# A change to a kernel

A Trainium2 kernel in Tile. Each change is traced through the code before it is run; then its result is given, and at the end why.

## The inputs

From the reference program:

~~~python
D_MODEL = 2048
BATCH = 1
SEQ = 512
DEPTH = 1
CHUNK = 64
MEM_TOKENS = 256
NORM_EPS = 1e-6
GDN_HEAD_DIM = 128
GDN_WIDTH = D_MODEL // 2
GDN_HEADS = GDN_WIDTH // GDN_HEAD_DIM
GDN_CONV = 4
GDN_COLS = 4 * GDN_WIDTH + 2 * GDN_HEADS
RWKV_HEAD_DIM = 64
RWKV_WIDTH = D_MODEL - GDN_WIDTH
RWKV_HEADS = RWKV_WIDTH // RWKV_HEAD_DIM
RWKV_DECAY_RANK = 64
RWKV_AAA_RANK = 64
RWKV_GATE_RANK = 160
RWKV_GN_EPS = 64e-5
RWKV_COLS = 3 * RWKV_WIDTH + RWKV_DECAY_RANK + RWKV_AAA_RANK + RWKV_GATE_RANK
IN_PROJ_COLS = GDN_COLS + RWKV_COLS
XA_HEADS = 4
XA_HEAD_DIM = D_MODEL // XA_HEADS
D_FF = 4 * D_MODEL
kernel_name = "hybrid_gdn_rwkv7_xattn_block"
~~~

The reference program's inputs, by name, type and shape:

~~~text
x: float32 [1, 512, 2048]
mem: float32 [1, 256, 2048]
norm_mix: float32 [1, 2048]
w_in: float32 [1, 2048, 7472]
gdn_conv_w: float32 [1, 4, 3072]
gdn_A_log: float32 [1, 8]
gdn_dt_bias: float32 [1, 8]
gdn_norm_w: float32 [1, 128]
rwkv_mu: float32 [1, 3360]
rwkv_w0: float32 [1, 1024]
rwkv_w2: float32 [1, 64, 1024]
rwkv_a0: float32 [1, 1024]
rwkv_a2: float32 [1, 64, 1024]
rwkv_g2: float32 [1, 160, 1024]
rwkv_k_k: float32 [1, 1024]
rwkv_k_a: float32 [1, 1024]
rwkv_r_k: float32 [1, 16, 64]
rwkv_ln_w: float32 [1, 1024]
rwkv_ln_b: float32 [1, 1024]
w_out: float32 [1, 2048, 2048]
norm_xattn: float32 [1, 2048]
norm_mem: float32 [1, 2048]
xattn_wq: float32 [1, 2048, 2048]
xattn_wk: float32 [1, 2048, 2048]
xattn_wv: float32 [1, 2048, 2048]
xattn_wo: float32 [1, 2048, 2048]
norm_mlp: float32 [1, 2048]
mlp_w_up: float32 [1, 2048, 8192]
mlp_w_down: float32 [1, 8192, 2048]
norm_final: float32 [2048]
~~~

## The kernel

This version passes the check below. Parts that the changes do not touch are left out, as marked.

~~~python
import math
from contextlib import ExitStack
import numpy as np
import concourse.bass as bass
import concourse.tile as tile
from concourse import mybir
F32 = mybir.dt.float32
F32R = mybir.dt.float32r
AF = mybir.ActivationFunctionType
ALU = mybir.AluOpType
AX = mybir.AxisListType
PSUM = bass.MemoryType.PSUM
DRAM = bass.MemoryType.DRAM
P = 128
T = 512
M = 256
KD = 16
# ... lines 18 to 59 left out
def build(tc, I, out):
    nc = tc.nc
    V, S, GP, PE = nc.vector, nc.scalar, nc.gpsimd, nc.tensor
    es = ExitStack()
    pc = es.enter_context(tc.tile_pool(name="pc", bufs=1))
    pd = es.enter_context(tc.tile_pool(name="pd", bufs=1, space=DRAM))
    ps = es.enter_context(tc.tile_pool(name="ps", bufs=1, space=PSUM))
    pw = es.enter_context(tc.tile_pool(name="pw", bufs=1))
    pa = es.enter_context(tc.tile_pool(name="pa", bufs=1))
    pq_cm = tc.tile_pool(name="pq", bufs=1)
    pq = pq_cm.__enter__()
    prm = pc.tile([P, NPRM], F32, name="prm")
    nc.sync.dma_start(prm, I["prm"])
    NC0 = 256
    cst0 = pc.tile([P, NC0], F32, name="cst0")
    cst = pq.tile([P, NCST - NC0], F32, name="cst")
    def K(name):
        o, w = CST[name]
        return cst0[:, o:o + w] if o < NC0 else cst[:, o - NC0:o - NC0 + w]
    def col(name, i=0):
        o, w = PRM[name]
        return prm[:, o + i:o + i + 1]
    def cols(name):
        o, w = PRM[name]
        return prm[:, o:o + w]
    ident, ones = K("ident"), K("ones")
    def cbias(v, nm):
        t = pc.tile([P, 1], F32, name=f"cb_{nm}")
        V.memset(t, float(v))
        return t
    b_eps6 = cbias(1e-6, "e6")
    b_gn = cbias(64e-5, "gn")
    b_one = cbias(1.0, "one")
# ... lines 93 to 100 stand in the diff
    def split(src, hi, lo, gain=None):
        if gain is None:
            S.copy(hi, src)
            V.tensor_tensor(out=lo, in0=src, in1=hi.bitcast(F32), op=ALU.subtract)
        else:
            S.activation(hi, src, AF.Copy, scale=gain)
            V.scalar_tensor_tensor(out=lo, in0=src, scalar=gain, in1=hi.bitcast(F32),
                                   op0=ALU.mult, op1=ALU.subtract)
    NWR, NWS, NY = 3, 2, 4
    wcnt, scnt = [0], [0]
    def wraw():
        wcnt[0] += 1
        return tile_of(pw, [P, 1024], F32, "wraw", f"wraw{wcnt[0]}", NWR)
    def wsplit():
        scnt[0] += 1
        return (tile_of(pw, [P, 1024], F32R, "whi", f"whi_{scnt[0]}", NWS),
                tile_of(pw, [P, 1024], F32R, "wlo", f"wlo_{scnt[0]}", NWS))
    def wload(src):
        raw = wraw()
        nc.sync.dma_start(raw if len(src.shape) == 2 else raw.rearrange("p (a b) -> p a b", b=P), src)
        hi, lo = wsplit()
        split(raw, hi, lo)
        return hi, lo
    def gemm(pt, wsrc, nk, hi, lo):
        for h in range(nk // 8):
            wh, wl = wload(wsrc[:, h * 1024:(h + 1) * 1024] if nk > 8 else wsrc)
            for kk in range(8):
                k = h * 8 + kk
                sl = slice(kk * P, (kk + 1) * P)
                mm(pt, wh[:, sl], hi[k], start=(k == 0), stop=False)
                mm(pt, wh[:, sl], lo[k], start=False, stop=False)
                mm(pt, wl[:, sl], hi[k], start=False, stop=(k == nk - 1))
    clock = dict.fromkeys(("PE", "DVE", "ACT", "POOL", "SP"), 0.0)
# ... lines 134 to 136 left out
    def tile_of(pool, shape, dt, tag, nm, bufs):
        t = pool.tile(shape, dt, tag=tag, name=nm, bufs=bufs)
# ... lines 139 to 147 left out
    class Lane:
        def __init__(self, eng, key, wait=0.0, margin=0.0):
            self.eng, self.key, self.slack = eng, key, (wait, margin)
        def __getattr__(self, nm):
            def op(*a, **k):
                aps = [x for x in list(a) + [k[n] for n in sorted(k) if n != "out"] if isinstance(x, bass.AP)]
                out = k["out"] if "out" in k else aps.pop(0)
                return self.key, nm, getattr(self.eng, nm), a, k, out, aps, self.slack
            return op
    SL, SM = Lane(nc.sync, "SP", wait=6000.0), Lane(nc.sync, "SP", margin=2500.0)
    DV, AC, GS, TE, SY = (Lane(e, k) for e, k in ((V, "DVE"), (S, "ACT"), (GP, "POOL"), (PE, "PE"), (nc.sync, "SP")))
    def cost(op):
        eng, nm, _, a, k, out, ins, _ = op
        n = out.free_size()
        if eng == "PE":
            l = ins[0]
            if l.dtype == F32R:
                return n * 0.417 + (13.3 if state["shape"] is None else 120.0)
            sh = (l.partition_size(), l.free_size())
            sw = 0 if state["shape"] == sh or sh == (128, 128) else 100
            if nm == "transpose":
                return sw + (110 if sh[0] > 64 else 40)
            if sh == (64, 64):
                return sw + (32 if op[5].tensor.name[:2] in ("ri", "gi", "pa", "pv", "pu", "pw", "pk", "po", "pp") else 59)
# ... lines 172 to 174 left out
        if eng == "DVE":
            if nm == "memset":
                return 60 + 0.3 * n
            if nm == "tensor_scalar":
                return 210 + 0.45 * n
            if nm == "tensor_tensor_scan":
                return 90 + 2.2 * n
            return 190 + 1.05 * n if nm == "scalar_tensor_tensor" else 154 + 1.05 * n
# ... lines 183 to 186 left out
        if eng == "POOL":
            return 116 + 0.75 * n if nm == "memset" else 235 + 2.3 * n
        return 100.0
    def start(op):
        eng, out = op[0], where(op[5])
        t = clock[eng]
        for b, log in [(where(i), landed) for i in op[6]] + [(out, landed), (out, seen)]:
            x, by = log.get(b, (0.0, eng))
            if eng == "SP" and by == "DMA" and b == out and log is landed:
# ... lines 196 to 198 left out
    def issue(op):
        eng, nm, f, a, k, out, ins, slack = op
# ... lines 201 to 211 left out
        if eng == "PE":
# ... lines 213 to 222 left out
    def chain(gen, rank, done=None):
        chains.append([gen, rank, done, None, None])
    def after(*ev):
        return lambda: ev in events
    def run():
        while chains:
            best = None
            for c in list(chains):
                while c[3] is None:
                    if c[4] is not None:
# ... lines 233 to 237 left out
                    except StopIteration:
                        chains.remove(c)
                        if c[2] is not None:
# ... lines 241 to 244 left out
                    else:
                        c[3] = r if isinstance(r, list) else [r]
                if c[3] is None:
                    continue
                t = max(start(o) for o in c[3])
                key = (t + (0 if c[3][0][0] == "PE" else 150 * c[1]), c[1])
                if best is None or key < best[0]:
                    best = (key, c)
            if best is None:
                assert not chains or any(c[4] is None or c[4]() for c in chains), "stuck"
# ... lines 255 to 259 left out
    def rsq_(o, x, scale, eps, bias=None):
        yield AC.activation(o, x, AF.Ln, bias=eps, scale=scale)
        if bias is None:
# ... lines 263 to 265 left out
    def split_(src, hi, lo, gain=None):
        if gain is None:
            yield AC.copy(hi, src)
            yield DV.tensor_tensor(out=lo, in0=src, in1=hi.bitcast(F32), op=ALU.subtract)
        else:
            yield AC.activation(hi, src, AF.Copy, scale=gain)
            yield DV.scalar_tensor_tensor(out=lo, in0=src, scalar=gain, in1=hi.bitcast(F32),
                                          op0=ALU.mult, op1=ALU.subtract)
    lock = []
    def sums_(pt, which, sq):
        yield lambda: not lock
        lock.append(pt)
        hi, lo = (tile_of(pm, [P, 512], F32R, t, f"{t}_{pt.tensor.name}", 1) for t in ("sumh", "suml"))
        yield from split_(sq, hi, lo)
        yield TE.matmul(pt, which, lo, start=True, stop=False)
        yield TE.matmul(pt, which, hi, start=False, stop=True)
        lock.pop()
    def act_tile(nm, dt=F32R):
        return tile_of(pa, [P, 512], dt, "act", nm, 32)
# ... lines 285 to 291 left out
    def tl(tag, w=512, bufs=1, shape=None):
        cnt[0] += 1
        return tile_of(pm, shape or [P, w], F32, tag, f"{tag}_{cnt[0]}", bufs)
# ... lines 295 to 299 left out
    mem4 = [I["memT"][:, k4 * 4:k4 * 4 + 4, :] for k4 in range(4)]
    NSQ = (50, 51, 52, 53)
    wq = [("w", I["w_in"][n][:, h * 1024:(h + 1) * 1024]) for h in range(2) for n in range(2)]
    for n in range(2, NIN):
        wq += [("s", mem4[j]) for j in range(4) if n == NSQ[j]]
        wq += [("w", I["w_in"][n][:, h * 1024:(h + 1) * 1024]) for h in range(2)]
    kpo = [(0, 0), (1, 0), (0, 1), (1, 1)] + [(n, h) for n in range(2, KD) for h in range(2)]
    hk = [("w", I["wk"][n][:, h * 1024:(h + 1) * 1024]) for n, h in kpo]
    wq += [("m", m) for m in mem4[:3]] + hk[:1] + [("m", mem4[3])] + hk[1:]
    wq += [("w", I["wqT"][n][:, g * 1024:(g + 1) * 1024]) for n in range(KD) for g in range(2)]
    NKP, NKQ = 2 * NIN, 2 * NIN + 2 * KD
    raws, halves, used, whole, piece = {}, {}, set(), set(), {}
# ... lines 312 to 320 left out
    def loader():
        w = nm = 0
        for i, (kind, _) in enumerate(wq):
            yield lambda: i in raws
            if kind == "w":
                if w in (2, 3):
                    hi, lo = (tile_of(pm, [P, 1024], F32R, t, f"w{t}", 1) for t in ("BK", "AR", "GA", "GB")[2 * w - 4:2 * w - 2])
                else:
                    prev = w - 4 if w in (4, 5) else w - NWS
                    if prev >= 0:
                        yield lambda: prev in used
# ... lines 332 to 340 left out
            else:
                yield from (memory if kind == "m" else squares)(nm % 4, raws[i])
                nm += 1
# ... lines 344 to 347 left out
    def consts():
        yield lambda: len(xr) == KD
        yield SY.dma_start(cst0, I["cst"][:, 0:NC0])
        yield SY.dma_start(cst, I["cst"][:, NC0:])
# ... lines 352 to 360 left out
    def half(i):
# ... lines 362 to 366 left out
    def xload(k):
        xr[k] = tl(("gq", "gk", "gv", "gz", "gkn", "gqn", "gEs", "gEG", "gqd", "gAq", "gkt", "tA", "E2", "k", "kp", "Kt")[k])
        return SY.dma_start(xr[k], I["xT"][:, k, :])
    def xin():
        for k in range(KD):
            hi, lo = act_tile(f"xhi{k}"), act_tile(f"xlo{k}")
            yield from split_(xr[k], hi, lo, col("norm_mix", k))
            xhi.append(hi)
            xlo.append(lo)
            if k + XA < KD:
                yield xload(k + XA)
    def xsum():
        yield AC.activation(rstd[:, 0:1], b_one, AF.Ln)
        for k in range(KD):
            yield lambda: len(xhi) > k
            if k == 0:
                yield AC.activation(acc, xr[k], AF.Square)
            else:
                sq = short()
                yield AC.activation(sq, xr[k], AF.Square)
                yield DV.tensor_tensor(out=acc, in0=acc, in1=sq, op=ALU.add)
        yield after("consts")
        pt = psb("pss", "scr", 1)
        yield TE.matmul(pt, ones, acc, start=True, stop=True)
# ... lines 391 to 415 left out
    def gemm_(pts, his, los, first, nk=KD, left=None):
        w = len(pts)
        for h in range(nk // 8):
            for j in range(w):
                yield half(first + h * w + j)
            for kk in range(8):
                k = h * 8 + kk
                sl = slice(kk * P, (kk + 1) * P)
# ... lines 424 to 436 left out
    def projections():
# ... lines 438 to 451 left out
            pt = psb(f"py{n}", "mm", 2)
# ... lines 453 to 456 left out
        for i, (n, h) in enumerate(kpo):
            if h == 0:
                yield after("kp", n - 2) if n >= 2 else after("py", NIN - 1)
                kpt[n] = psb(f"kp{n}", "mm", 2)
# ... lines 461 to 463 left out
            for k in range(8 * h, 8 * h + 8):
                yield lambda: len(mhl) > k
                sl = slice(k % 8 * P, k % 8 * P + P)
# ... lines 467 to 475 left out
        for i in range(2 * KD):
# ... lines 477 to 480 left out
            pts = [psb(f"kq{n}_{g}_{hh}", ("mm", "mg")[hh], 2) for hh in range(2)]
            for hh, pt in enumerate(pts):
                for d in range(4):
                    k = g * 8 + hh * 4 + d
                    sl = slice((hh * 4 + d) * P, (hh * 4 + d + 1) * P)
# ... lines 486 to 507 left out
        for hh, pt in enumerate(pts):
# ... lines 509 to 573 left out
        pt = psb("prt", "scg", 1)
# ... lines 575 to 580 left out
    TAU = [0] * 4 + [1] * 4
# ... lines 582 to 607 left out
    def inverse_blocks(nm, store, m, tags, temps, ready, out, moved=False):
# ... lines 609 to 612 left out
        s1, s2 = temps()
# ... lines 614 to 626 left out
        Ud = D
# ... lines 628 to 644 left out
    def inverse_levels(nm, Tm, Tt, N3, tags, big):
# ... lines 646 to 650 left out
        for l in range(2):
            mk = K("lv64")[:, l * 64:(l + 1) * 64].unsqueeze(1).broadcast_to([P, 2, 64])
            xt = tl(tags[0])
            X = v(xt)
            px = [psb(f"{nm}x{l}", "mg"), psb(f"{nm}w{l}", "mg")]
# ... lines 656 to 659 left out
            A, B = psb(f"{nm}u{l}", "mg"), psb(f"{nm}t{l}", "mg")
# ... lines 661 to 672 left out
        for f, pt in ((0, A), (2, B)):
            yield DV.tensor_tensor(out=Tm[hA, f:f + 2], in0=Tm[hA, f:f + 2], in1=v(pt)[hA, 0:2], op=ALU.add)
        for f, pt, x in ((0, A, Tt[hB, 0:2]), (2, B, big[hB, 2:4, 64:128])):
# ... lines 676 to 682 left out
        for f, pt, x in ((0, A, Tt[hA, 0:2]), (2, B, big[hA, 2:4, 0:64])):
# ... lines 684 to 687 left out
    def rwkv(j):
# ... lines 689 to 713 left out
        yield AC.activation(sq, k_, AF.Square, scale=col("kk", j))
# ... lines 715 to 768 left out
        CS = [slice(c * 64, (c + 1) * 64) for c in range(8)]
# ... lines 770 to 783 left out
        pat = [psb(f"pat{j}"), psb(f"pau{j}", "scr", 1)]
# ... lines 785 to 794 left out
        pak, pkv = [psb(f"pak{j}"), psb(f"pal{j}", "scr", 1)], psb(f"pkv{j}")
# ... lines 796 to 811 left out
        for l in range(2):
            X = c3(tl("k"))
# ... lines 814 to 819 left out
            p2 = psb(f"ri{j}u{l}")
            up = [prod(h ^ TAU[c], h ^ TAU[c], p2[:, CS[c]], X[:, c, :], Tt[:, c, :]) for h, c in L4 + H4]
            if l == 0:
                p1 = [psb(f"ri{j}s{l}", "scr", 1), psb(f"ri{j}t{l}")]
# ... lines 824 to 833 left out
        SWAP = ((slice(0, P), slice(0, P), slice(0, 256)), (hA, hB, slice(256, 512)), (hB, hA, slice(256, 512)))
        for o, i, c in SWAP:
            yield AC.copy(ov[i if c.start else o, c], pov[o, c])
        pq_ = [psb(f"pu{j}"), psb(f"pwt{j}")]
# ... lines 838 to 841 left out
        for h in (0, 1):
            for f in (0, 1):
                c = slice(f * 4 or 1, f * 4 + 4)
                yield AC.copy(WTz[HALF[h], c.start - 1:c.stop - 1, h * 64:h * 64 + 64],
# ... lines 846 to 851 left out
        yield AC.copy(lgs[0:96, 0:2 * P], lg[0:96, :])
        yield AC.copy(lgs[96:128, 0:P], lg[96:128, 0:P])
        yield DV.tensor_tensor(out=lgs[:, 2 * P:3 * P], in0=lg[:, 0:P], in1=lgs[:, 0:P].bitcast(F32), op=ALU.subtract)
        yield DV.tensor_tensor(out=lgs[64:96, P:2 * P], in0=lg[64:96, P:2 * P], in1=lgs[64:96, P:2 * P].bitcast(F32),
                               op=ALU.subtract)
        for c in range(7):
            if c > 0:
                p1 = psb(f"rs1_{j}_{c}", "scr", 1)
                yield TE.matmul(p1[:, 0:64], WTz[:, c - 1, :], Qs[:, CS[c]], start=True, stop=True)
                yield DV.tensor_tensor(out=U[:, CS[c]], in0=p1[:, 0:64], in1=U[:, CS[c]], op=ALU.add)
            p3 = psb(f"rs3_{j}_{c}", "scr", 1)
# ... lines 863 to 866 left out
            yield TE.matmul(p3[:, 0:64], BTz[:, c, :], U[:, CS[c]], start=True, stop=True)
            yield DV.scalar_tensor_tensor(out=Qs[:, nx], in0=p3[:, 0:64], scalar=lm, in1=Qs[:, nx],
                                          op0=ALU.mult, op1=ALU.add)
        p1 = psb(f"rs1_{j}_7", "scr", 1)
        yield TE.matmul(p1[:, 0:64], WTz[:, 6, :], Qs[:, CS[7]], start=True, stop=True)
        yield DV.tensor_tensor(out=U[:, CS[7]], in0=p1[:, 0:64], in1=U[:, CS[7]], op=ALU.add)
        if j < 7:
            yield after("front", j + 1)
        pos = [psb(f"po{j}", "scr", 1), psb(f"pp{j}")]
# ... lines 876 to 887 left out
        yield AC.activation(sq, cen, AF.Square)
        pvr = psb(f"pvr{j}", "scr", 1)
        yield from sums_(pvr, bonesr, sq)
        yield from rsq_(sq, pvr, 1.0 / 64, b_gn)
        pg = psb(f"pgt{j}", "scr", 1)
# ... lines 893 to 901 left out
    def gdn(h):
# ... lines 903 to 905 left out
        def conv(i, s, tag):
# ... lines 907 to 914 left out
            yfree.append(ys.pop(base + i))
# ... lines 916 to 919 left out
        def normed(x, bias, tag, nm):
            sq = gsh()
            yield AC.activation(sq, x, AF.Square)
            pn = psb(f"gn{h}_{nm}", "mg")
# ... lines 924 to 938 left out
        for c in range(4):
            cs = slice(c * P, (c + 1) * P)
            yield DV.scalar_tensor_tensor(out=E[:, cs], in0=E[:, cs], scalar=RT[:, c, 0, h:h + 1],
                                          in1=K("mbias"), op0=ALU.subtract, op1=ALU.min)
# ... lines 943 to 948 left out
        pkk = psb(f"pkk{h}", "mg")
        for c in range(4):
            cs = slice(c * P, (c + 1) * P)
# ... lines 952 to 965 left out
        pqk = psb(f"pqk{h}", "mg")
        for c in range(4):
            cs = slice(c * P, (c + 1) * P)
# ... lines 969 to 971 left out
        pkt = psb(f"pkt{h}", "mg")
        for c in range(4):
            cs = slice(c * P, (c + 1) * P)
# ... lines 975 to 979 left out
        pvt = psb(f"pvt{h}", "mg")
        for c in range(4):
            cs = slice(c * P, (c + 1) * P)
# ... lines 983 to 991 left out
        yfree.append(ys.pop(base + 3))
# ... lines 993 to 997 left out
        for c in range(4):
            cs = slice(c * P, (c + 1) * P)
            r1 = vb[:, cs]
            if c > 0:
                p1 = psb(f"gs1_{h}_{c}", "scg", 1)
                yield TE.matmul(p1[:, 0:P], wd[:, cs], Ss[:, cs], start=True, stop=True)
                r1 = short(P, "sg")
                yield DV.tensor_tensor(out=r1, in0=vb[:, cs], in1=p1[:, 0:P], op=ALU.subtract)
            p2 = psb(f"gs2_{h}_{c}", "scg", 1)
            yield TE.matmul(p2[:, 0:P], TtG[:, c, :], r1, start=True, stop=True)
            yield DV.tensor_copy(vns[:, cs], p2[:, 0:P])
            if c == 3:
                break
            p3 = psb(f"gs3_{h}_{c}", "scg", 1)
            yield TE.matmul(p3[:, 0:P], kt[:, cs], vns[:, cs], start=True, stop=True)
            nx = slice((c + 1) * P, (c + 2) * P)
            if c == 0:
                yield DV.tensor_copy(Ss[:, nx], p3[:, 0:P])
            else:
                yield DV.scalar_tensor_tensor(out=Ss[:, nx], in0=Ss[:, cs], scalar=eg[:, c:c + 1], in1=p3[:, 0:P],
                                              op0=ALU.mult, op1=ALU.add)
        po = psb(f"gpo{h}", "scg", 1)
        for c in range(4):
            cs = slice(c * P, (c + 1) * P)
# ... lines 1022 to 1025 left out
        yield AC.copy(o, po)
        sq = gsh()
        yield AC.activation(sq, o, AF.Square)
# ... lines 1029 to 1039 left out
    def squares(k4, raw):
        if k4 == 0:
            yield lambda: bool(yfree)
            macc.append(yfree.pop())
        mc = ybuf[macc[0]][:, 0:512]
        yield AC.activation(raw, raw, AF.Square)
        a, b = raw[:, 0:512], raw[:, 512:1024]
# ... lines 1047 to 1053 left out
    def memory(k4, raw):
        for i in range(4):
# ... lines 1056 to 1058 left out
            yield from split_(raw[:, i * M:(i + 1) * M], t[:, 0:M], t[:, M:2 * M], col("norm_mem", k))
            mhl.append(t)
    def memnorm(pt, mw):
# ... lines 1062 to 1064 left out
        yield AC.copy(mrs, mw)
# ... lines 1066 to 1093 left out
    hp = [ph.tile([P, 2, T], F32, tag=f"h{i}", name=f"h{i}", bufs=1) for i in range(8)]
    hres = [hp[k // 4 * 2 + k % 2][:, k // 2 % 2] for k in range(16)]
    def btile(nm, dt=F32R):
        return ph.tile([P, 512], dt, tag="actb", name=nm, bufs=24)
    def sl2(w=512):
        cnt[0] += 1
        return ph.tile([P, 512], F32, tag="sl", name=f"sl{cnt[0]}", bufs=3)[:, 0:w]
    pz_cm = tc.tile_pool(name="pz", bufs=1, reuse_waits="tile")
    pz = pz_cm.__enter__()
    HA, HB = slice(0, M), slice(M, 2 * M)
    comb = [[None] * 8 for _ in range(7)]
    B11, T1, T2, T3, T4, B22, B21 = range(7)
    def put(i, k, src):
        t = comb[i][k]
        S.copy(t[:, HA], src)
        V.tensor_tensor(out=t[:, HB], in0=src, in1=t[:, HA].bitcast(F32), op=ALU.subtract)
    def sub(o, a, b):
        V.tensor_tensor(out=o, in0=a, in1=b, op=ALU.subtract)
    def place(i, k, e, o):
        differ(i, e, o)
        put(i, k, block(i, e, o))
    def differ(i, e, o):
        if i == T1:
            sub(e[:, HA], e[:, HB], e[:, HA])
        elif i == T2:
            sub(e[:, HA], o[:, HB], e[:, HA])
# ... lines 1120 to 1129 stand in the diff
            r = p_.tile([P, 1024], F32, tag=tag, name=f"{tag}_{cnt[0]}", bufs=bufs)[:, 0:w] \
                if p_ is pw else p_.tile([P, pool[1]], F32, tag=tag, name=f"{tag}_{cnt[0]}", bufs=bufs)[:, 0:w]
# ... lines 1132 to 1168 stand in the diff
            a21 = wraw2(1)
# ... lines 1170 to 1214 stand in the diff
        o = t[:, 512:1024] if k < 6 else rstd if k == 7 else ph.tile([P, T], F32, tag="acc", name="mxo6", bufs=1)
        pair[k] = t[:, 0:512], o
        for j in range(2):
            nc.sync.dma_start(pair[k][j], mixd[2 * k + j])
    def spread(*which):
        for i, k in which:
            comb[i][k] = (btile if k < 3 or i == B21 and k < 6 else act_tile)(f"ob{i}_{k}")
            place(i, k, *pair[k])
    order = tc.manual_schedule(engines={nc.vector.engine, nc.scalar.engine})
    order.__enter__()
    vhl = []
    vsteps = [("v", n, h) for n in range(KD) for h in range(2)] + \
             [("o", h * 4 + g, q) for h in range(4) for g in range(4) for q in range(2)]
    banks, wts = {}, {}
    def weights(s):
        kind, n, h = vsteps[s]
        src = I["wv"][n] if kind == "v" else I["wo"][n % 4, n // 4]
        wts[s] = wload(src[:, h * 1024:(h + 1) * 1024])
    def vmultiply(s):
        kind, n, h = vsteps[s]
        wh, wl = wts.pop(s)
        if kind == "v":
            if h == 0:
                banks[n] = psb(f"vp{n}", "mm", 2)
            pt = banks[n]
            for k in range(h * 8, h * 8 + 8):
                sl = slice(k % 8 * P, k % 8 * P + P)
                if k == 0:
                    mm(pt, wh[:, sl], mhl[k], start=True, stop=False)
                mm(pt[:, 0:M], wl[:, sl], mhl[k][:, 0:M], start=False, stop=False)
                if k > 0:
                    mm(pt, wh[:, sl], mhl[k], start=False, stop=k == KD - 1)
            return
        if h == 0:
            banks[n] = [psb(f"vo{n}_{mt}", ("mg", "mm")[n % 2]) for mt in range(2)]
        for mt in range(2):
            for e in range(2):
                d = h * 2 + e
                sl = slice(e * 512, e * 512 + 512)
                hi, lo = vhl[n // 4 * 4 + d]
                vh, vl = hi[:, mt * P:(mt + 1) * P], lo[:, mt * P:(mt + 1) * P]
                mm(banks[n][mt], vh, wh[:, sl], start=(d == 0), stop=False)
                mm(banks[n][mt], vh, wl[:, sl], start=False, stop=False)
                mm(banks[n][mt], vl, wh[:, sl], start=False, stop=(d == 3))
    def leave(s):
# ... lines 1260 to 1262 left out
        if kind == "v":
            pt = banks.pop(n)
# ... lines 1265 to 1267 left out
            u, t = rstd[:, M:2 * M], sl2(M)
            S.copy(u, pt[:, M:2 * M])
            V.tensor_tensor(out=t, in0=pt[:, 0:M], in1=u, op=ALU.add)
            V.tensor_tensor(out=t, in0=t, in1=mrs, op=ALU.mult)
            parts[n] = t
            return
        for mt, pt in enumerate(banks.pop(n)):
            ev = sl2()
            S.copy(ev, pt)
# ... lines 1277 to 1279 left out
    made_at = {6 + 8 * k + x: [(i, k)] for k in range(3)
               for x, i in enumerate((B11, T1, B22, T2, B21, T3, None, T4)) if i is not None}
    made_at.update({33: [(B11, 3), (B11, 4)], 35: [(T1, 3), (B11, 5)], 37: [(T1, 4), (B11, 6)], 38: [(T1, 5)],
                    39: [(T1, 6), (B11, 7)], 41: [(T2, 3), (B21, 3)], 42: [(T1, 7)], 43: [(T2, 4), (B21, 4)],
                    45: [(T2, 5), (B21, 5)], 46: [(T2, 6)], 47: [(T2, 7)], 49: [(T3, 3)], 50: [(T3, 4)],
                    51: [(T3, 5)], 52: [(T3, 6)], 53: [(T3, 7)], 54: [(T4, 3)], 55: [(T4, 4)], 57: [(T4, 5)],
                    58: [(T4, 6)], 59: [(T4, 7), (B22, 3)], 61: [(B22, 4), (B22, 5)]})
    weights(0)
    for s in range(64):
        items = [(i, k) for i, k in made_at.get(s, ())]
        for i, k in items:
            comb[i][k] = (btile if k < 3 or i == B21 and k < 6 else act_tile)(f"ob{i}_{k}")
# ... lines 1292 to 1296 left out
        if s > 1 and vsteps[s - 2][0] == "v" and vsteps[s - 2][2]:
            n = vsteps[s - 2][1]
            split(parts.pop(n), *vhl[n])
        if s in staged:
            stage(staged[s])
        srcs = [(comb[i][k], block(i, *pair[k])) for i, k in items]
        for t, x in srcs:
            S.copy(t[:, HA], x)
        for t, x in srcs:
            V.tensor_tensor(out=t[:, HB], in0=x, in1=t[:, HA].bitcast(F32), op=ALU.subtract)
        vmultiply(s)
    order.__exit__(None, None, None)
    leave(63)
    def finish(n, acc):
        if n == 0:
            S.activation(acc, hres[n], AF.Square)
        else:
            sq = sl2()
            S.activation(sq, hres[n], AF.Square)
            V.tensor_tensor(out=acc, in0=acc, in1=sq, op=ALU.add)
    hh_, hl_, sqsum = [], [], []
    def second(n):
        hi, lo = act_tile(f"hh{n}"), act_tile(f"hl{n}")
        split(hres[n], hi, lo, col("norm_xattn", n))
        hh_.append(hi)
        hl_.append(lo)
    for p in range(8):
        xs = [None, None]
# ... lines 1325 to 1343 stand in the diff
                S.activation(acc, c, AF.Square)
            else:
                sq = sl2()
# ... lines 1347 to 1353 stand in the diff
    def ctile(nm):
        return pl.tile([P, 512], F32R, tag="actc", name=nm, bufs=10)
    rcol = pc.tile([P, 4], F32, name="rcol")
    nrcol = pc.tile([P, 4], F32, name="nrcol")
    def norm():
        pcol = psb("pcol")
        for t in range(4):
            mm(pcol[:, t:t + 1], sqsum[0][:, t * P:(t + 1) * P], ones[:, 0:1])
        rsq(rcol, pcol[:, 0:4], 1.0 / 2048, b_eps6)
        V.tensor_scalar(out=rcol, in0=rcol, scalar1=512.0 ** -0.5, scalar2=None, op0=ALU.mult)
        V.tensor_scalar(out=nrcol, in0=rcol, scalar1=-1.0, scalar2=None, op0=ALU.mult)
    prob = [btile(f"pr{m}", F32) for m in range(16)]
    phi = [ctile(f"phi{m}") for m in range(8)]
    plo = [(ctile if m < 2 else btile)(f"plo{m}") for m in range(8)]
    begun = []
    def attend(pt, wh, wl, half):
        for kk in range(4 * half, 4 * half + 4):
            sl = slice(kk * P, (kk + 1) * P)
            mm(pt, wh[:, sl], phi[kk], start=kk == 0, stop=False)
            mm(pt, wh[:, sl], plo[kk], start=False, stop=False)
            mm(pt, wl[:, sl], phi[kk], start=False, stop=kk == 7)
    turn = []
    def softmax(t):
        g, pts, probs = turn[0]
        mx, nb, sm = (pl.tile([P, 2], F32, tag=f"{x}1", name=f"{x}{g}_{t}", bufs=4) for x in ("mx", "nb", "sm"))
        V.tensor_reduce(out=mx, in_=pts[t].rearrange("p (e m) -> p e m", m=M), axis=AX.X, op=ALU.max)
        V.tensor_scalar(out=nb, in0=mx, scalar1=nrcol[:, t:t + 1], scalar2=None, op0=ALU.mult)
        prs = [prob[g * 8 + t * 2 + e][:, 0:M] for e in range(2)]
        for e, pr in enumerate(prs):
            S.activation(pr, pts[t][:, e * M:(e + 1) * M], AF.Exp, bias=nb[:, e:e + 1], scale=rcol[:, t:t + 1],
                         accum_out=sm[:, e:e + 1])
        V.reciprocal(out=sm, in_=sm)
        for e, pr in enumerate(prs):
            V.tensor_scalar(out=pr, in0=pr, scalar1=sm[:, e:e + 1], scalar2=None, op0=ALU.mult)
        probs += prs
    def turned():
        g, _, probs = turn.pop(0)
        for e in range(2):
            for mt in range(2):
                pt = psb(f"ptr{g}_{e}_{mt}", "mm", 2)
                for t in range(4):
                    PE.transpose(pt[:, t * P:(t + 1) * P], probs[t * 2 + e][:, mt * P:(mt + 1) * P], ident)
                kk = (g * 2 + e) * 2 + mt
                S.copy(phi[kk], pt)
                V.tensor_tensor(out=plo[kk], in0=pt, in1=phi[kk].bitcast(F32), op=ALU.subtract)
    for g in range(2):
        banks = (("mm", 2), ("mg", 2), ("mg", 2), ("mm", 2)), (("scr", 1), ("scg", 1), ("mx", 2), ("mx", 2))
        pts = [psb(f"sc{g}_{t}", *banks[g][t]) for t in range(4)]
        for n2 in range(8):
            cnt[0] += 1
            raw = pw.tile([P, 1024], F32, tag="wraw", name=f"kqr{cnt[0]}", bufs=NWR)
            for i in range(2):
                nc.sync.dma_start(raw[:, i * 512:(i + 1) * 512], KQd[2 * n2 + i][:, g * 512:(g + 1) * 512])
            wh = pw.tile([P, 1024], F32R, tag="whi", name=f"kqh{cnt[0]}", bufs=NWS)
            wl = pw.tile([P, 1024], F32R, tag="wlo", name=f"kql{cnt[0]}", bufs=NWS)
            split(raw, wh, wl)
# ... lines 1410 to 1427 left out
        if g == 1:
            for n in range(2):
                begun.append((psb(f"at{n}", "mg"), *wload(VOd[0][:, :, n * P:(n + 1) * P])))
                attend(*begun[n], 0)
        turn.append((g, pts, []))
# ... lines 1433 to 1436 left out
    def alloc(ks):
        for i in range(7):
            for k in ks:
                made[0] += 1
                comb[i][k] = (act_tile if made[0] <= 32 else btile)(f"cb{i}_{k}")
# ... lines 1442 to 1444 left out
    for n in range(KD):
# ... lines 1446 to 1449 left out
            pt = psb(f"at{n}", "mm", 2)
            gemm(pt, VOd[n // 4][:, :, (n % 4) * P:(n % 4 + 1) * P], 8, phi, plo)
        V.tensor_tensor(out=hres[n], in0=hres[n], in1=pt, op=ALU.add)
        if n == KD - 1:
            alloc([7])
        g = sl2()
        S.activation(g, hres[n], AF.Copy, scale=col("norm_mlp", n))
        if n % 2 == 0:
            ge = g
        if n % 2 == 0 and n < KD - 2:
            for i in (B11, T1):
                place(i, n // 2, ge, None)
        elif n % 2 == 1:
            for i in range(2, 7) if n < KD - 2 else (B11, B21, T1, T2, T4, T3, B22):
                place(i, n // 2, ge, g)
        finish(n, acc)
    pl_cm.__exit__(None, None, None)
    Ud = [pd.tile([P, 2, 512], F32, name=f"ud{i}", tag=f"ud{i}") for i in range(32)]
    pu_cm = tc.tile_pool(name="pu", bufs=1, reuse_waits="tile")
    pu = pu_cm.__enter__()
    uhl = [], []
    def usplit(f):
        if f >= 8:
            r = sl2()
        elif f % 2:
            r = ph.tile([P, T], F32, tag="acc", name=f"ur{f}", bufs=1)
        else:
            r = pu.tile([P, T], F32, tag="ur", name=f"ur{f}", bufs=1)
        nc.sync.dma_start(r, Ud[f // 2][:, f % 2, :])
        if f >= 8:
            V.tensor_tensor(out=r, in0=r, in1=rstd, op=ALU.mult)
        hi, lo = act_tile(f"uh{f}"), act_tile(f"ul{f}")
        if f < 56:
            split(r, hi, lo)
        else:
            for t, half in ((hi, HA), (lo, HB)):
                split(r[:, half], t[:, HA], t[:, HB])
        uhl[0].append(hi)
# ... lines 1488 to 1499 stand in the diff
                mm(pt, ones, acc)
                V.tensor_scalar(out=rstd, in0=pt, scalar1=1.0 / 2048, scalar2=1e-6, op0=ALU.mult, op1=ALU.add)
            if 3 < p < 8 and i == T1:
                c = slice((p - 4) * P, (p - 3) * P)
                V.reciprocal(out=rstd[:, c], in_=rstd[:, c])
            if 7 < p < 16 and i in (B11, T3):
                f = p - 8
                if i == B11:
                    ahead.append(pu.tile([P, T], F32, tag="ur", name=f"ua{f}", bufs=1))
                    nc.sync.dma_start(ahead[f], Ud[f // 2][:, f % 2, :])
                else:
                    V.tensor_tensor(out=ahead[f], in0=ahead[f], in1=rstd, op=ALU.mult)
                    nc.scalar.dma_start(Ud[f // 2][:, f % 2, :], ahead[f])
# ... lines 1513 to 1520 stand in the diff
        if k % 2:
            cnt[0] += 1
            t = pu.tile([P, 1024], F32, tag="wraw2", name=f"de{cnt[0]}", bufs=3)
            a, b = t[:, 0:T], t[:, T:2 * T]
        else:
            a = pu.tile([P, T], F32, tag="ur", name=f"de{f}", bufs=1)
            b = ph.tile([P, T], F32, tag="acc", name=f"do{f}", bufs=1)
        for j, r in enumerate((a, b)):
            nc.sync.dma_start(r, Ud[f // 2][:, j, :])
        yield
        for j, r in enumerate((a, b)):
            V.tensor_tensor(out=r, in0=r, in1=rstd, op=ALU.mult)
            hi, lo = act_tile(f"uh{f + j}"), act_tile(f"ul{f + j}")
            split(r, hi, lo)
            for half, t in zip(uhl, (hi, lo)):
                half += [None] * (f + j + 1 - len(half))
                half[f + j] = t
            yield
        for i, src, x, y in ((T1, HA, a[:, HB], a[:, HA]), (T2, HA, b[:, HB], a[:, HA]),
                             (T3, HB, b[:, HB], a[:, HB]), (T4, HA, b[:, HA], a[:, HA])):
            sub(a[:, src], x, y)
            t = btile(f"dt{i}_{f}")
            split(a[:, src], t[:, HA], t[:, HB])
            dcomb[e][i].append(t)
            yield
    def dblock(e, i, k):
        if i in dcomb[e]:
            return dcomb[e][i][k][:, HA], dcomb[e][i][k][:, HB]
        f = e * 8 + 2 * k + (i != B11)
        c = HB if i == B22 else HA
        return uhl[0][f][:, c], uhl[1][f][:, c]
    def downunit(e, g, aside):
        def raw(i):
            cnt[0] += 1
            r = wraw() if i in (0, 3) else pu.tile([P, 1024], F32, tag="wraw2", name=f"dr{cnt[0]}", bufs=3)
            nc.sync.dma_start(r, I["w_dm"][e - 1, g // 2, i])
            return r
        def ws():
            cnt[0] += 1
            return pu.tile([P, 1024], F32, tag="ws", name=f"dws{cnt[0]}", bufs=2)
        def product(i, a, tag):
            hi, lo = wsplit()
            split(a, hi, lo)
            pt = psb(f"d{e}_{g}_{i}", tag, 2)
            for q in range(2):
                o = pt[:, q * M:q * M + M]
                for k in range(4):
                    sl = slice(q * 512 + k * P, q * 512 + k * P + P)
                    bh, bl = dblock(e, i, k)
                    mm(o, hi[:, sl], bh, start=q + k == 0, stop=False)
                    mm(o, hi[:, sl], bl, start=False, stop=False)
                    mm(o, lo[:, sl], bh, start=False, stop=q == 1 and k == 3)
            next(aside, None)
            return pt
        two = lambda a: a.rearrange("p (q t) -> p q t", t=M)
        def add(m, half, src):
            h = hp[2 * g + m][:, :, half]
            V.tensor_tensor(out=h, in0=h, in1=two(src), op=ALU.add)
        def summed(a, b):
            o = sl2()
            V.tensor_tensor(out=o, in0=a, in1=b, op=ALU.add)
            return o
        a11, a12, a21, a22 = raw(0), raw(3), raw(1), raw(2)
        p1 = product(B11, a11, "mm")
        s1, s2 = ws(), ws()
        V.tensor_tensor(out=s1, in0=a21, in1=a22, op=ALU.add)
        p2 = product(B21, a12, "mg")
        sub(s2, s1, a11)
        u1 = sl2()
        S.copy(u1, p1)
        add(0, HA, p1)
        p6 = product(T2, s2, "mx")
        sub(a21, a11, a21)
        add(0, HA, p2)
        p5 = product(T1, s1, "mm")
        u2 = summed(u1, p6)
        add(0, HB, u2)
        sub(a12, a12, s2)
        p7 = product(T3, a21, "mg")
        add(0, HB, p5)
        add(1, HB, p5)
        p3 = product(B22, a12, "mx")
        u3 = summed(u2, p7)
        add(1, HA, u3)
        add(1, HB, u3)
        p4 = product(T4, a22, "mm")
        add(0, HB, p3)
        add(1, HA, p4)
    def aside(e, g):
# ... lines 1610 to 1615 left out
        elif g % 2:
            both = [downpair(e + 1, g - 1), downpair(e + 1, g)]
            while both:
                for x in list(both):
                    if next(x, both) is both:
                        both.remove(x)
                yield
    for e in range(7):
        uh, ul = uhl[0][e * 8:], uhl[1][e * 8:]
        for g in range(4):
# ... lines 1626 to 1628 left out
            else:
                for n in range(4 * g, 4 * g + 4):
                    pt = psb(f"dn{e}_{n}", "mm", 2)
                    gemm(pt, I["w_dn"][e, n], 8, uh, ul)
                    V.tensor_tensor(out=hres[n], in0=hres[n], in1=pt, op=ALU.add)
                    for _ in range(2):
                        next(beside, None)
            for _ in beside:
# ... lines 1637 to 1640 left out
    where_ = [(n, half) for half in (HA, HB) for n in range(KD)]
    wts, outs, sqs, ready = {}, {}, {}, []
    NGP = 5
    def multiply(s):
        n, half = where_[s]
        outs[s] = pt = psb(f"dn7_{s}", "mm", 2)
        wh, wl = wts[s]
        u = uhl[half is HB][56:]
        for k in range(8):
            sl = slice(k * P, k * P + P)
            if s < 31:
                mm(pt, wh[:, sl], u[k], start=k == 0, stop=False)
            else:
                mm(pt[:, HA], wh[:, sl], u[k][:, HA], start=k == 0, stop=False)
                mm(pt[:, HA], wh[:, sl], u[k][:, HB], start=False, stop=False)
            mm(pt[:, HA], wl[:, sl], u[k][:, HA], start=False, stop=k == 7)
    def collect(s):
        n, half = where_[s]
        h = hres[n][:, half]
        for part in ((HA, HB) if s < 31 else (HA,)):
            V.tensor_tensor(out=h, in0=h, in1=outs[s][:, part], op=ALU.add)
    def squared(s):
        n, half = where_[s]
        sqs[s] = sq = acc[:, half] if n == 0 else sl2(M)
        S.activation(sq, hres[n][:, half], AF.Square)
    def summed(s):
        n, half = where_[s]
        if 0 < n < KD - 1:
            V.tensor_tensor(out=acc[:, half], in0=acc[:, half], in1=sqs[s], op=ALU.add)
    def total(half, sq):
        pt = psb("pss3")[:, HA]
        mm(pt, ones, acc[:, half], start=True, stop=False)
        mm(pt, ones, sq, start=False, stop=True)
        return pt
    def scaled(n, half):
        h = hres[n][:, half]
        V.scalar_tensor_tensor(out=h, in0=h, scalar=col("norm_final", n), in1=rstd[:, half],
                               op0=ALU.mult, op1=ALU.mult)
        (nc.sync if n % 2 or half is HA else nc.scalar).dma_start(out[n][:, half], h)
    wts[0] = wload(I["w_dn"][7, 0])
    for s in range(32):
        if s:
            collect(s - 1)
        if s < 31:
            wts[s + 1] = wload(I["w_dn"][7, where_[s + 1][0]])
# ... lines 1686 to 1689 left out
        if s == 17:
            S.activation(rstd[:, HA], total(HA, sqs[15]), AF.Ln, bias=b_eps6, scale=1.0 / 2048)
        elif s == 18:
            S.activation(rstd[:, HA], rstd[:, HA], AF.Exp, scale=-0.5)
            ready += range(KD)
        elif s == 22:
            S.activation(rcol[:, 0:1], rstd[:, 0:1], AF.Sqrt)
        elif 24 <= s < 24 + NGP:
            S.activation(hres[s - 24][:, HB], hres[s - 24][:, HB], AF.Copy, scale=col("norm_final", s - 24))
        for _ in range((s > 18) + (18 < s < 24)):
            if ready:
                scaled(ready.pop(0), HA)
    collect(31)
    squared(31)
    pt = psb("pss4")
    for b in range(2):
        c = slice(M + b * P, M + b * P + P)
        mm(pt[:, b:b + 1], acc[:, c], ones[:, 0:1], start=True, stop=False)
        mm(pt[:, b:b + 1], sqs[31][:, b * P:b * P + P], ones[:, 0:1], start=False, stop=True)
    S.activation(rcol[:, 0:2], pt[:, 0:2], AF.Sqrt, bias=b_eps6, scale=1.0 / 2048)
    V.reciprocal(out=rcol[:, 0:2], in_=rcol[:, 0:2])
    row = psb("row")
    diag = sl2(M)
    V.tensor_scalar(out=diag[:, 0:P], in0=ident, scalar1=rcol[:, 0:1], scalar2=None, op0=ALU.mult)
    S.activation(diag[:, P:M], ident, AF.Copy, scale=rcol[:, 1:2])
    mm(row[:, HA], ones, diag)
    S.copy(rstd[:, HB], row[:, HA])
    done = sorted([(7 * i, i) for i in range(NGP)] + [(4 * (i - NGP), i) for i in range(NGP, KD)])
    for i, (_, n) in enumerate(done):
        h = hres[n][:, HB]
        if n < NGP:
            GP.tensor_tensor(out=h, in0=h, in1=rstd[:, HB], op=ALU.mult)
        else:
            V.scalar_tensor_tensor(out=h, in0=h, scalar=col("norm_final", n), in1=row[:, HA],
                                   op0=ALU.mult, op1=ALU.mult)
        (nc.scalar if i % 2 else nc.sync).dma_start(out[n][:, HB], h)
# ... lines 1726 to 1728 left out
def layout(inputs):
    a = {k: np.asarray(v) for k, v in inputs.items()}
    f = np.float32
    D = 2048
# ... lines 1733 to 1747 left out
    for j in range(8):
        s = slice(j * P, (j + 1) * P)
# ... lines 1750 to 1753 left out
    def put(name, arr, rows=slice(0, P)):
# ... lines 1755 to 1776 left out
    put("dtb", a["gdn_dt_bias"][0].reshape(8, 1), slice(32, 40))
    put("alog", a["gdn_A_log"][0].reshape(8, 1), slice(32, 40))
# ... lines 1779 to 1795 left out
    d["w_up"] = blocks7(a["mlp_w_up"][0])
# ... lines 1797 to 1816 left out
~~~

## The check

Each version is built for the chip and then run in the instruction-level simulator with its race detector on. The run must end, and the outputs must be finite and agree with the reference within bounds. A version can fail by a data race, a semaphore race, a deadlock, NaN or inf, wrong values, a read of memory that it has not written, or a refusal by the build. The simulator fills memory that was never written with NaN and refuses most reads of bytes that still belong to an earlier tile. Tile gives a tile its slot at its first write; tiles of one tag take their slots in the order in which the code first writes them, while other ready work may be reordered; a deadlock over slots is found when the kernel is built.

## Change 1, to the kernel above

~~~diff
--- before.py
+++ after.py
@@ -93,8 +93,8 @@
     b_lq = cbias(-0.5 * math.log(128.0), "lq")
     def psb(nm, tag="mx", bufs=2):
         return tile_of(ps, [P, 512], F32, tag, nm, bufs)
-    def mm(o, l, r, start=True, stop=True):
-        PE.matmul(o, l, r, start=start, stop=stop)
+    def mm(o, l, r, start=True, stop=True, again=False):
+        PE.matmul(o, l, r, start=start, stop=stop, skip_group_check=again)
     def rsq(o, x, scale, eps):
         S.activation(o, x, AF.Ln, bias=eps, scale=scale)
         S.activation(o, o, AF.Exp, scale=-0.5)
@@ -1120,10 +1120,11 @@
         elif i == T3:
             sub(e[:, HB], o[:, HB], e[:, HB])
         elif i == T4:
-            sub(e[:, HA], e[:, HA], o[:, HA])
+            sub(e[:, HA], o[:, HA], e[:, HA])
     def block(i, e, o):
         return o[:, HB] if i == B22 else o[:, HA] if i == B21 else e[:, HB] if i == T3 else e[:, HA]
-    def strassen(nm, pool, src, ks, done, used=None, first=False, wide=(), sums=None):
+    kept = []
+    def strassen(nm, pool, src, ks, done, used=None, first=False, sums=None):
         w = len(ks) * P
         def raw(p_, tag, bufs, i):
             cnt[0] += 1
@@ -1132,37 +1133,34 @@
             if i is not None:
                 nc.sync.dma_start(r, src[i])
             return r
-        def product(i, tag, a):
+        def product(i, a, pt, start=False):
             cnt[0] += 1
             hi = pw.tile([P, 1024], F32R, tag="whi", name=f"whi{cnt[0]}", bufs=NWS)[:, 0:w]
             lo = pw.tile([P, 1024], F32R, tag="wlo", name=f"wlo{cnt[0]}", bufs=NWS)[:, 0:w]
             split(a, hi, lo)
-            pt = psb(f"{nm}_{i}", tag)
-            pa_ = pt[:, HA]
             last = len(ks) - 1
             for zs in (range(last), range(last, last + 1)) if first else (range(last + 1),):
                 for z in zs:
-                    k, sl = ks[z], slice(z * P, z * P + P)
-                    if i in wide:
-                        mm(pt, hi[:, sl], comb[i][k], start=z == 0, stop=False)
-                    else:
-                        mm(pa_, hi[:, sl], comb[i][k][:, HA], start=z == 0, stop=False)
-                        mm(pa_, hi[:, sl], comb[i][k][:, HB], start=False, stop=False)
+                    mm(pt, hi[:, z * P:z * P + P], comb[i][ks[z]], start=start and z == 0, stop=False, again=True)
                 for z in zs:
-                    mm(pa_, lo[:, z * P:z * P + P], comb[i][ks[z]][:, HA], start=False, stop=z == last)
+                    mm(pt[:, HA], lo[:, z * P:z * P + P], comb[i][ks[z]][:, HA], start=False, stop=z == last, again=True)
             if used:
                 used(i)
-            return (pa_, pt[:, HB]) if i in wide else (pa_,)
-        def plus(o, a, p, op=ALU.add):
-            for x in p:
-                add(o, a, x, op)
-                a = o
-        def add(o, a, b, op=ALU.add):
+        def take(o, pt):
+            S.copy(o, pt[:, HB])
+            V.tensor_tensor(out=o, in0=pt[:, HA], in1=o, op=ALU.add)
+        def gain(o, pt):
+            for part in (HA, HB):
+                V.tensor_tensor(out=o, in0=o, in1=pt[:, part], op=ALU.add)
+        def combine(o, a, b, op=ALU.subtract):
+            o = o or raw(pool[0], "ws", 2, None)
             V.tensor_tensor(out=o, in0=a, in1=b, op=op)
+            return o
         def wraw2(i):
             return raw(pool[0], "wraw2", 3, i)
-        def ws():
-            return raw(pool[0], "ws", 2, None)
+        def tile2(j):
+            return sums[j] if sums else sl2()
+        x, y, z = (psb(f"{nm}_{t}", tag) for t, tag in (("x", "mx"), ("y", "mm"), ("z", "mg")))
         a11 = raw(pw, "wraw", NWR, 0)
         if first:
             a12, a22 = raw(pw, "wraw", NWR, 3), raw(pw, "wraw", NWR, 2)
@@ -1170,45 +1168,52 @@
         else:
             a21 = raw(pw, "wraw", NWR, 1)
             a22, a12 = wraw2(2), wraw2(3)
-        p1 = product(B11, "mx", a11)
-        c1 = sums[0] if sums else sl2()
-        c11, c12 = u1, u4 = c1[:, HA], c1[:, HB]
-        S.copy(u1, p1[0])
-        for x in p1[1:]:
-            add(u1, u1, x)
+        product(B11, a11, x, True)
         if first:
-            p2 = product(B21, "mg", a12)
-            p4 = product(T4, "mx", a22)
-        s1 = ws()
-        add(s1, a21, a22)
-        p5 = product(T1, "mg", s1)
-        s2 = ws()
-        add(s2, s1, a11, ALU.subtract)
-        p6 = product(T2, "mm", s2)
-        c2 = sums[1] if sums else sl2()
-        c21, c22 = u3, u2 = c2[:, HA], c2[:, HB]
-        plus(u2, u1, p6)
+            v = psb(f"{nm}_v", "scr", 1)
+            product(B21, a12, y, True)
+            product(T4, a22, v, True)
+        s1 = combine(None, a21, a22, ALU.add)
+        while kept:
+            kept.pop(0)()
+        c1 = tile2(0)
+        product(T1, s1, z, True)
+        take(c1[:, HA], x)
+        s2 = combine(None, s1, a11)
+        product(T2, s2, x)
+        c2 = tile2(1)
+        take(c2[:, HB], z)
         if first:
-            plus(c11, u1, p2)
-        plus(u4, u2, p5)
-        add(a21, a11, a21, ALU.subtract)
-        p7 = product(T3, "mm", a21)
-        plus(u3, u2, p7)
-        plus(c22, u3, p5)
-        done(1, HB, c2)
-        if not first:
-            p4 = product(T4, "mx", a22)
-        plus(c21, u3, p4, ALU.subtract)
-        done(1, HA, c2)
-        s4 = ws()
-        add(s4, a12, s2, ALU.subtract)
-        p3 = product(B22, "mg", s4)
-        plus(c12, u4, p3)
-        done(0, HB, c1)
-        if not first:
-            p2 = product(B21, "mm", a12)
-            plus(c11, u1, p2)
-        done(0, HA, c1)
+            gain(c1[:, HA], y)
+            s4 = combine(a12, a12, s2)
+            combine(a21, a11, a21)
+            product(B22, s4, z)
+            take(c1[:, HB], x)
+            product(T3, a21, x)
+            gain(c1[:, HB], z)
+            done(0, c1)
+            S.copy(c2[:, HA], v[:, HB])
+            V.tensor_tensor(out=c2[:, HA], in0=c2[:, HA], in1=v[:, HA], op=ALU.add)
+            def rest():
+                for half in (HA, HB):
+                    gain(c2[:, half], x)
+                done(1, c2)
+        else:
+            product(B21, a12, y, True)
+            combine(a21, a11, a21)
+            take(c1[:, HB], x)
+            product(T3, a21, x)
+            gain(c1[:, HA], y)
+            combine(a12, a12, s2)
+            product(B22, a12, z)
+            gain(c2[:, HB], x)
+            product(T4, a22, x)
+            gain(c1[:, HB], z)
+            done(0, c1)
+            def rest():
+                take(c2[:, HA], x)
+                done(1, c2)
+        kept.append(rest)
     pair = [None] * 8
     def stage(k):
         t = pz.tile([P, 1024], F32, tag="wraw2" if k < 6 else "ws", name=f"mx{k}", bufs=3 if k < 6 else 2)
@@ -1325,19 +1330,17 @@
         def used(i):
             if i == T1:
                 if p == 0:
-                    spread((B22, 6), (B22, 7))
+                    spread((B21, 6), (B21, 7))
                 for j in (1, 0):
                     xs[j] = sl2()
                     nc.sync.dma_start(xs[j], I["xT"][:, 2 * p + j, :])
             elif i == T2 and p == 0:
-                spread((B21, 6), (B21, 7))
+                spread((B22, 6), (B22, 7))
                 sqsum.append(ph.tile([P, T], F32, tag="acc", name="acc1", bufs=1))
             if p == 7 and i in (T2, T3):
                 for n in range(2) if i == T2 else range(2, 4):
                     second(n)
-        def gained(j, half, c):
-            if half is HB:
-                return
+        def gained(j, c, p=p, xs=xs):
             V.tensor_tensor(out=c, in0=c, in1=xs[j], op=ALU.add)
             acc = sqsum[0]
             if p == 0 and j:
@@ -1347,7 +1350,8 @@
                 S.activation(sq, c, AF.Square)
                 V.tensor_tensor(out=acc, in0=acc, in1=sq, op=ALU.add)
         strassen(f"op{p}", (pz, 1024), [I["w_out"][p, i] for i in range(4)], list(range(8)), gained, used,
-                 wide=(B11, T2, T3) if 0 < p < 7 else (), sums=hres[2 * p:2 * p + 2])
+                 sums=hres[2 * p:2 * p + 2])
+    kept.pop()()
     pz_cm.__exit__(None, None, None)
     pl_cm = tc.tile_pool(name="pl", bufs=1, reuse_waits="tile")
     pl = pl_cm.__enter__()
@@ -1488,12 +1492,10 @@
         uhl[1].append(lo)
     ahead = []
     for p in range(32):
-        def square(i, half, c):
-            t = c[:, half]
-            S.activation(t, t, AF.Relu)
-            S.activation(t, t, AF.Square)
-            if half is HA:
-                nc.scalar.dma_start(Ud[p][:, i, :], c)
+        def square(i, c, p=p):
+            S.activation(c, c, AF.Relu)
+            S.activation(c, c, AF.Square)
+            nc.scalar.dma_start(Ud[p][:, i, :], c)
         def used(i):
             if p == 0 and i == B21:
                 pt = psb("pss2")
@@ -1513,8 +1515,8 @@
             if p == 31 and i in (T1, T2, T3):
                 for f in (range(0, 3), range(3, 6), range(6, 8))[i - T1]:
                     usplit(f)
-        strassen(f"up{p}", (pu, 1024), [I["w_up"][p, i] for i in range(4)], list(range(8)), square, used, p == 0,
-                 range(7) if 0 < p < 31 else ())
+        strassen(f"up{p}", (pu, 1024), [I["w_up"][p, i] for i in range(4)], list(range(8)), square, used, p == 0)
+    kept.pop()()
     dcomb = {e: {i: [] for i in (T1, T2, T3, T4)} for e in range(1, 7)}
     def downpair(e, k):
         f = e * 8 + 2 * k
~~~

### Trace

1. The diff, hunk by hunk.
- `mm` gains `again`, passed on as `skip_group_check`.
- `differ` for T4 flips its sign.
- `strassen` loses `wide`. `product` now takes a bank and a start flag and always multiplies 512 columns. `take`, `gain`, `combine`, `tile2` and a list `kept` are new, and banks x (mx), y (mm), z (mg) are made at the top.
- The body is reordered. P6, P7 and (when not `first`) P4 accumulate into x, and P3 into z. `done` is now `done(j, c)`, once per row block. `done(1, c2)` is deferred in `rest`. v (scr, 1) exists for `first` only.
- `used` of the w_out phase swaps the B21 and B22 spreads. `gained` loses its half argument and binds `p` and `xs`. `kept.pop()()` follows the loop.
- `square` works on full tiles. Its loop also ends in `kept.pop()()`.

2. Is the algebra intact? Take A as the weight blocks and not `first`. x = P1, and c1[HA] = P1. z = P5, and c2[HB] = P5. x += P6 makes U2, and c1[HB] = U2. x += P7 makes U3. c1[HA] += y gives P1+P2 = C11. c2[HB] += x gives P5+U3 = C22. z += P3, so c1[HB] = U2+P5+P3 = C12. x += P4 gives U3+P4. T4 is now `o[:, HA] - e[:, HA]` = B21 - T2, the old sign reversed, so C21 = U3 + P4 replaces U3 - P4. `downpair` computes its own T4 and its code is untouched. For `first`, c2[HA] = P4 and c2[HB] = P5, and `rest` adds both halves of U3 to each. Both forms give the right products.

3. Do the written-bits support accumulation after an engine has read the bank? The first matmul of x has start=True and covers all 512 columns. By the Trainium skill's PSUM page, first_mm clears the bank's bits and then sets those of its output, and later matmuls without it add where the bit is set. It also allows a synchronised read in mid-group. x, y, z and v are separate banks, so no start clears another group. With `first`, only z == 0 carries start. The `lo` part adds to HA only, which matches hi/lo splitting: HA+HB is summed afterwards. This closes.

4. Bank slots with the deferred read. mx has 2 slots. x of p stays live until `kept.pop(0)()` in p+1, which runs after `product(B11, a11, x, True)` of p+1. That first write needs the second slot, freed by x of p-1, whose `rest` ran inside p. At up p=0, pss2 also takes mx in `used(B21)`, but it is read at once, so x of p=1 finds a slot. y and z are read within their own call. scr is used once. No cycle appears.

5. SBUF slots. ws holds s1 and s2 only; S4 is written in place in a12, after P2 consumed its split, and s2 is still live. In the first w_out call, the two ws slots hold the staged pairs 6 and 7. The remaining spreads are B21 and B22, whose `block` reads `o` only, and `o` is rstd or the acc tile, so s1 can take a ws slot. B21 is spread after T1, before `product(B21, ...)`, and B22 after T2, before `product(B22, ...)`. In the up loop, sl has 3 slots. c2 of p is released by `rest` before c2 of p+1 is made. c1 of p+1 is first written by `take`, after `rest`. This holds.

6. The deferred closures. `gained(j, c, p=p, xs=xs)` binds its own p and xs. xs[1] of p is read by `rest` before `used(T1)` of p+1 loads new sl tiles: held are xs[1], then sq, within 3. `square` binds p, so Ud[p] is the right one. `kept` is emptied after each loop.

7. Who first writes the accumulator `acc1`? At p == 0, `used(T2)` runs `sqsum.append(ph.tile(... tag="acc", name="acc1", bufs=1))`, which writes nothing. The only initialising line is under `if p == 0 and j:` and is `S.activation(acc, c, AF.Square)`. The else branch squares into sl2 and then does `V.tensor_tensor(out=acc, in0=acc, in1=sq, op=ALU.add)`.

8. The order of calls before the change was `done(1, HB, c2)` (returned at once), `done(1, HA, c2)`, `done(0, HB, c1)` (returned), `done(0, HA, c1)`. The first effective call had j=1, so acc was written by the Square and then extended by j=0.

9. The order after the change, p=0, `first` False: after `gain(c1[:, HB], z)` comes `done(0, c1)`. That is `gained(0, c1)` with p=0 and j=0. `0 == 0 and 0` is false, so the else branch runs and reads `acc` of acc1, which no instruction has written. The tag acc last held mxo6, the staged mix half read by the B21 and B22 spreads. The read therefore meets bytes of an earlier tile, or unwritten ones.

10. Could something initialise it in between? `rest` of p=0 runs in p=1, before T1, and calls `gained(1, c2)`, which with bound p=0 does Square into acc, too late. The printed lines between the append and `done(0, c1)` contain no write of `sqsum[0]`. Even if the read were tolerated, this late Square would overwrite the j=0 square, so the sum of squares for the attention norm would miss row block 0.

11. Remaining places. `o = o or raw(...)` tests an access pattern for truth; it is taken as true, and whether the builder accepts that is not printed. `square` now activates 512 contiguous columns and the store follows both halves of c, so its operands are legal. At p=31, `usplit` reads Ud of rows 0 to 3, stored long before.

12. Weighing. The algebra, banks and slots hold. The swapped order of j=0 and j=1 makes the first use of acc1 a read on every schedule, in the first w_out call, before any numerical consequence could be seen at an output. The lost square would be a later fault. The forecast is an unwritten or stale-tile read.

Verdict before the run: it reads memory that it has not written, or goes out of bounds (chance of passing: 4 in 100).

### Result

The version read memory that it had not written, or went out of bounds.

~~~text
RuntimeError: Attempt to read data for sbuf tensor acc1_14134 (id: 1688) accessed memory that's potentially conflicting with
  - mxo6_13059 (line 1220, 
~~~

## Trying a fix

Steps 7 to 10 found this fault: `acc1_14134` is read over bytes of `mxo6_13059`, the tag's earlier tile; the message is cut after line 1220. The initialising Square must go to the call that now comes first, `done(0, c1)`, which also preserves both squares.

~~~diff
--- before.py
+++ after.py
@@ -1344,5 +1344,5 @@
             V.tensor_tensor(out=c, in0=c, in1=xs[j], op=ALU.add)
             acc = sqsum[0]
-            if p == 0 and j:
+            if p == 0 and not j:
                 S.activation(acc, c, AF.Square)
             else:
~~~

The call with p=0, j=0 now writes acc1 by Square, and the deferred j=1 call adds its square through `sl2()`. At that point xs[1] and sq need at most two of the three sl slots beside a finished xs[0]. B21 and B22 are spread from mxo6 before acc1 is written. The build already ended with one sq in this call pair, so slots should hold. A numerical fault hidden so far in the reordered products is the remaining risk, a small one. Chance of passing: 88 in 100.

The patched version passed the check.

The run confirms that with `if p == 0 and not j:` the accumulator is written before it is read, and that the outputs agree with the reference; the patched version was not run on a chip. The patch cures the fault and gives up nothing: the deferred `rest`, the bank accumulation and the new order all stay. No printed line shows another place to mend, since `square` in the up loop keeps no accumulator.

## Why change 1 failed

The rule that decides the case is the check's: most reads of bytes that still belong to an earlier tile are refused, and the add's read of `acc1` is one of them. Before the change, the non-`first` path called `done(1, HA, c2)` ahead of `done(0, HA, c1)`, so the j=1 call initialised the tile.

A chip would be harmed too, by the code (not run): the add takes stale bytes, and the deferred Square then drops the squares of `hres[0]` from the sum behind `norm()`.

The trace in hindsight. The forecast was right, and steps 7 to 10 decided it and hold. The patched version passes with the rest of the change in place. That settles step 11's doubt about `o = o or raw(...)`, which the build accepts, and bears out in the simulator the algebra, bank and slot findings of steps 2 to 6. The lost square of step 10 belongs to the same condition, and the patched version does not have it, since j=0 writes first and j=1 adds. Its numerical effect in the failing version was never seen, because the run stopped at the read.

To carry over. When a change reorders or defers callbacks, find which call initialises each shared accumulator and check that its condition still selects the call that now runs first.
